# A change to a kernel

A Trainium2 kernel in Tile. Each change is traced through the code before it is run; then its result is given, and at the end why.

## The inputs

From the reference program:

~~~python
D_MODEL = 2048
BATCH = 1
SEQ = 256
DEPTH = 2
N_EVEN = (DEPTH + 1) // 2
N_ODD = DEPTH // 2
A_HEADS = 8
A_DK = 128
A_DV = 128
A_QK = A_HEADS * A_DK
A_WIDTH = A_HEADS * A_DV
B_HEADS = 8
B_DK = 128
B_DV = 128
B_QK = B_HEADS * B_DK
B_WIDTH = B_HEADS * B_DV
CONV_K = 4
CHUNK = 64
EVEN_IN = 2 * A_QK + 2 * A_WIDTH + 2 * B_QK + 2 * B_WIDTH + 2 * B_HEADS
EVEN_OUT = A_WIDTH + B_WIDTH
C_HEADS = 16
C_GROUPS = 4
C_HPG = C_HEADS // C_GROUPS
C_DK = 128
C_DV = 128
C_Q = C_HEADS * C_DK
C_KV = C_GROUPS * C_DK
CMP_LEN = 32
CMP_STRIDE = 16
SEL_BLOCK = 64
N_SEL = 8
WINDOW = 512
Q_BLOCK = 128
SEL_Q_BLOCK = 64
SEL_FORCE = 1e4
ODD_IN = C_Q + 6 * C_KV + 3 * C_HEADS
ODD_OUT = C_HEADS * C_DV
D_FF = -(-8 * D_MODEL // (3 * 256)) * 256
NORM_EPS = 1e-6
NEG_INF = -1e30
kernel_name = 'hybrid_hgrn2_gdn_nsa_sandwich'
_drawn_inputs = setup_inputs
def setup_inputs(seed: int = 0) -> dict:
    key = jax.random.key(seed)
    ks = jax.random.split(key, 20)
    f32 = jnp.float32
    nrm = lambda k, shape: jax.random.normal(k, shape, f32)
    w = lambda k, shape, fan_in: nrm(k, shape) * fan_in ** -0.5
    dt = jnp.exp(jax.random.uniform(ks[6], (N_EVEN, B_HEADS), f32, np.log(1e-3), np.log(1e-1)))
    return {
        'x': nrm(ks[0], (BATCH, SEQ, D_MODEL)),
        'norm_g': 1.0 + 0.05 * nrm(ks[1], (DEPTH, 4, D_MODEL)),
        'ab_w_in': w(ks[2], (N_EVEN, D_MODEL, EVEN_IN), D_MODEL),
        'hgrn_lb_logits': 0.5 * nrm(ks[3], (N_EVEN, A_QK)),
        'gdn_conv_w': w(ks[4], (N_EVEN, CONV_K, 2 * B_QK + B_WIDTH), CONV_K),
        'gdn_a_log': jnp.log(jax.random.uniform(ks[5], (N_EVEN, B_HEADS), f32, 1.0, 16.0)),
        'gdn_dt_bias': dt + jnp.log(-jnp.expm1(-dt)),
        'hgrn_norm_g': 1.0 + 0.05 * nrm(ks[7], (N_EVEN, A_DV)),
        'gdn_norm_g': 1.0 + 0.05 * nrm(ks[8], (N_EVEN, B_DV)),
        'ab_w_out': w(ks[9], (N_EVEN, EVEN_OUT, D_MODEL), EVEN_OUT),
        'nsa_w_in': w(ks[10], (N_ODD, D_MODEL, ODD_IN), D_MODEL),
        'nsa_cmp_pos': 0.1 * nrm(ks[11], (N_ODD, 2, CMP_LEN, C_DK)),
        'nsa_cmp_w1': w(ks[12], (N_ODD, 2, CMP_LEN * C_DK, C_DK), CMP_LEN * C_DK),
        'nsa_cmp_w2': w(ks[13], (N_ODD, 2, C_DK, C_DK), C_DK),
        'nsa_w_out': w(ks[14], (N_ODD, ODD_OUT, D_MODEL), ODD_OUT),
        'ffn_w_gu': w(ks[15], (DEPTH, D_MODEL, 2 * D_FF), D_MODEL),
        'ffn_w_down': w(ks[16], (DEPTH, D_FF, D_MODEL), D_FF),
    }
def setup_inputs(seed=0):
    import zlib
    import numpy as np
    out = dict(_drawn_inputs(seed))
    spreads = {}
    factors = {}
    for name, (base, spread) in spreads.items():
        noise = np.random.default_rng([zlib.crc32(name.encode()), seed]).standard_normal(out[name].shape)
        drawn = base * np.exp(spread * noise) if base else spread * noise
        out[name] = __import__('jax').numpy.asarray(drawn.astype(out[name].dtype))
    for name, factor in factors.items():
        out[name] = (out[name] * factor).astype(out[name].dtype)
    return out
~~~

## The kernel

This version passes the check below. Parts that the changes do not touch are left out, as marked.

~~~python
import math
from contextlib import ExitStack
import numpy as np
import concourse.bass as bass
import concourse.tile as tile
from concourse import mybir
F32 = mybir.dt.float32
F32R = mybir.dt.float32r
I32 = mybir.dt.int32
U8 = mybir.dt.uint8
AF = mybir.ActivationFunctionType
OP = mybir.AluOpType
PSUM = bass.MemoryType.PSUM
DRAM = bass.MemoryType.DRAM
TABLES = {AF.Exp: "natural_log_exp_and_others", AF.Ln: "natural_log_exp_and_others",
          AF.Silu: "silu_and_others", AF.Sigmoid: "sigmoid_and_others"}
P = 128
T = 256
NT = T // P
D = 2048
DT = D // P
H = 8
D_FF = 5632
FT = D_FF // P
F_CUTS = (0, 15, 30, 44)
EPS = 1e-6
KC = 8
GRP = 4
NRAW = 4
NSPLIT = 9
LOOK = 6
AHEAD, MA, RA = 2, 2, 2
WARM = (1, 4, 10, 6)
SLACK = 0.0
SLACK_Q = -0.4
CH = KC * P
BIG = 1e30
NC_HEADS = 16
G = 4
HPG = 4
CMP_LEN = 32
CMP_STRIDE = 16
NCMP = (T - CMP_LEN) // CMP_STRIDE + 1
QSCALE = P ** -0.5
K0 = [0, 1, 2, 3, 8, 9, 10, 11, 12, 13, 4, 5, 14, 15, 6, 7]
LEVELS = (1, 2, 4, 8, 16, 32, 64)
C_ID, C_ONES, C_UC, C_UP, C_SF = range(5)
N_CONST = 5
B = 32
SMALL = [m for m in LEVELS if m < B]
class Clock:
    def __init__(self):
        self.at = dict(tensor=0.0, scalar=0.0, vector=0.0, gpsimd=0.0, sync=0.0)
        self.seen = {}
        self.chain = None
    @staticmethod
    def latency(a, b):
        if a == b == "tensor":
            return 0.0
        if a == "sync":
            return 2.0
        return 0.13 + 0.13 * (a == "tensor") + 0.15 * (b == "tensor")
    @staticmethod
    def span(ap):
        row = ap.ap[0][0]
        lo = ap.offset % row
        return lo, lo + 1 + sum((n - 1) * s for s, n in ap.ap[1:])
    def spend(self, engine, us, reads, writes):
        start = self.at[engine]
        spans = [(self.seen.setdefault(x.name, []), self.span(x), w) for xs, w in ((reads, False), (writes, True)) for x in xs]
        for seen, (lo, hi), write in spans:
            for lo1, hi1, end, by, wrote in seen:
                if lo < hi1 and lo1 < hi and (write or wrote):
                    start = max(start, end + self.latency(by, engine))
        end = self.at[engine] = start + us
        for seen, (lo, hi), write in spans:
            seen[:] = [e for e in seen if not (lo <= e[0] and e[1] <= hi and (write or (e[3] == engine and not e[4])))]
            seen.append((lo, hi, end, engine, write))
        if self.chain is not None:
            self.chain.ready = max(self.chain.ready, end + self.latency(engine, "tensor"))
    def wait(self, t):
        self.at["tensor"] = max(self.at["tensor"], t)
class Chain:
    def __init__(self, clock, steps):
        self.clock, self.steps, self.ready = clock, steps, clock.at["tensor"]
    def step(self):
        outer, self.clock.chain = self.clock.chain, self
        more = next(self.steps, "end") != "end"
        self.clock.chain = outer
        return more
class Timed:
    COST = dict(scalar=(0.1, 0.0009), vector=(0.06, 0.00105), gpsimd=(0.1, 0.0025))
    def __init__(self, engine, name, clock):
        self.engine, self.name, self.clock = engine, name, clock
    def enter(self, op, a, kw):
        if op == "dma_start":
            x, load = (kw["out"], True) if kw["out"].space != DRAM else (kw["in_"], False)
            self.clock.spend("sync", 0.1 + math.prod(x.shape[1:]) / 700, () if load else (x,), (x,) if load else ())
            return
        if op == "preload_act_table_set":
            self.clock.spend(self.name, 1.3, (), ())
            return
        aps = list(enumerate(a)) + list(kw.items())
        writes = [x for k, x in aps if k in (0, "out", "accum_out") and hasattr(x, "ap")]
        reads = [x for k, x in aps if k not in (0, "out", "accum_out") and hasattr(x, "ap")]
        n = math.prod(writes[0].shape[1:])
        if self.name == "tensor":
            passes = 2 if op == "transpose" else 1 if kw["rhs"].dtype == F32R else 4
            us = max(n * passes, 2 * writes[0].shape[0] * min(passes, 2)) / 2400
        else:
            fixed, each = self.COST[self.name]
            us = fixed + n * each * (1.6 if self.name == "gpsimd" and len(reads) < 2 else 1)
        self.clock.spend(self.name, us, reads, writes)
    def __getattr__(self, op):
        f = getattr(self.engine, op)
        def timed(*a, **kw):
            self.enter(op, a, kw)
            return f(*a, **kw)
        return timed
class TimedCore:
    def __init__(self, nc, clock):
        self.nc, self.clock = nc, clock
        for name in clock.at:
            setattr(self, name, Timed(getattr(nc, name), name, clock))
    def __getattr__(self, name):
        return getattr(self.nc, name)
class Weights:
    def __init__(self, nc, raw_pool, hi_pool, lo_pool):
        self.nc, self.raw_pool, self.hi_pool, self.lo_pool = nc, raw_pool, hi_pool, lo_pool
        self.loads = []
        self.items = []
        self.raw, self.there, self.parts = {}, {}, {}
        self.loaded = self.split = self.used = self.live = self.held = 0
    def add(self, src):
        kn, c = src.shape[1], src.shape[2]
        step = max(1, min(kn, CH // 2 // c, KC // 2))
        for k in range(0, kn, step):
            self.items.append((len(self.loads), k, min(step, kn - k), k + step >= kn))
        self.loads.append(src)
    def _load(self):
        src = self.loads[self.loaded]
        n = src.shape[1] * src.shape[2]
        raw = self.raw_pool.tile([P, CH], F32, name="raw", tag="raw")
        self.nc.sync.dma_start(out=raw[:, :n], in_=src.rearrange("p k c -> p (k c)"))
        self.raw[self.loaded], self.there[self.loaded] = raw, self.nc.clock.at["sync"] + 2.0
        self.loaded += 1
        self.live += 1
    def top_up(self, limit=NRAW):
        while self.loaded < len(self.loads) and self.live < limit:
            self._load()
    def _split(self):
        nc, i = self.nc, self.split
        ld, k, kn, last = self.items[i]
        while self.loaded <= ld:
            self._load()
        c = self.loads[ld].shape[2]
        w = self.raw[ld][:, k * c:(k + kn) * c]
        hi = self.hi_pool.tile([P, CH // 2], F32R, name="hi", tag="hi")[:, :kn * c]
        lo = self.lo_pool.tile([P, CH // 2], F32R, name="lo", tag="lo")[:, :kn * c]
        nc.scalar.copy(hi, w)
        nc.vector.tensor_sub(lo, w, hi.bitcast(F32))
        self.parts[i] = (hi, lo)
        self.held += 1
        if last:
            del self.raw[ld]
            self.live -= 1
        self.split += 1
        self.top_up()
    def prepare(self, n):
        while self.split < min(self.used + n, len(self.items)) and self.held < NSPLIT:
            ld = self.items[self.split][0]
            if self.there.get(ld, 1e9) > self.nc.clock.at["scalar"] + 0.5:
                break
            self._split()
    def take(self):
        i = self.used
        while self.split <= i:
            assert self.held < NSPLIT
            self._split()
        self.used += 1
        ld, k, kn, last = self.items[i]
        c = self.loads[ld].shape[2]
        hi, lo = self.parts.pop(i)
        return [(hi[:, j * c:(j + 1) * c], lo[:, j * c:(j + 1) * c]) for j in range(kn)]
    def free(self):
        self.held -= 1
def trunk(tc, I, out, depth=2, parts=("mix", "ffn")):
    clock = Clock()
    nc = TimedCore(tc.nc, clock)
    with ExitStack() as ctx:
        def pool(name, bufs, **kw):
            return ctx.enter_context(tc.tile_pool(name=name, bufs=bufs, **kw))
        cst = pool("cst", 1)
        big = pool("big", 1)
        W = Weights(nc, pool("wraw", NRAW), pool("whi", NSPLIT), pool("wlo", NSPLIT))
        ev = pool("ev", 2)
        psg = pool("psg", 4, space=PSUM)
        psx = pool("psx", 4, space=PSUM)
        ctx.enter_context(tc.manual_schedule())
        plan = []
        soon, queue = [], []
        S = {}
        def start(gens, steps):
            gens.append(Chain(clock, steps))
        def advance(gens, n, always=False):
            slack = SLACK if gens is soon else SLACK_Q
            for g in gens[:n]:
                if always:
                    clock.wait(g.ready - slack)
                if g.ready <= clock.at["tensor"] + slack and not g.step():
                    gens.remove(g)
        def tick():
            advance(soon, len(soon))
            advance(queue, 3)
        def flush(*lists):
            for gens in lists:
                while gens:
                    advance(gens, len(gens) if gens is soon else 3, always=True)
        def pause(n):
            for _ in range(n):
                yield
        def later(n, steps):
            yield from pause(n)
            yield from steps
        live = [0]
        spare, freed = set(), []
        held = {"g": 0, "u": 0}
        def grab(tag):
            while held[tag] >= 2:
                yield
            held[tag] += 1
        def drop(tag):
            held[tag] -= 1
        def ps_tile():
            while live[0] >= 4:
                assert soon
                advance(soon, len(soon), always=True)
            live[0] += 1
            if len(freed) > 3:
                clock.wait(freed.pop(0))
            return psg.tile([P, 2 * T], F32, name="ps", tag="ps")
        def ps_free(ps):
            if id(ps) in spare:
                spare.remove(id(ps))
            else:
                live[0] -= 1
                freed.append(clock.chain.ready if clock.chain else clock.at["vector"])
        px_uses = []
        def px(shape):
            x = psx.tile(shape, F32, name="px", tag="px")
            px_uses.append(clock.seen.setdefault(x[:].name, []))
            return x
        def after(*aps):
            for x in aps:
                lo, hi = clock.span(x)
                for lo1, hi1, end, by, wrote in clock.seen.get(x.name, ()):
                    if wrote and lo < hi1 and lo1 < hi:
                        clock.chain.ready = max(clock.chain.ready, end + clock.latency(by, "tensor"))
            yield
        def room(n):
            while True:
                t = max((e[2] + clock.latency(e[3], "tensor") for uses in px_uses[-4:][:n] for e in uses), default=0.0)
                if t <= clock.at["tensor"] + SLACK_Q:
                    return
                clock.chain.ready = max(clock.chain.ready, t)
                yield
        def call(f, *a):
            plan.append(lambda: f(*a))
        def products(src, xs, done, extra=False):
            kt, m = src.shape[1], src.shape[2]
            KH = KC // 2
# ... lines 272 to 329 left out
        def narrow_weights(src, raw, **kw):
            kt, m = src.shape[1], src.shape[2]
            ws = S["nw"] = [S["mx"].tile([P, kt // 2, 2, m], F32R, name="nw", bufs=2, **kw) for _ in range(2)]
            nc.gpsimd.dma_start(out=raw, in_=src)
            def steps():
                yield from pause(8)
                for i, w in enumerate(ws):
                    x = raw[:, i * kt // 2:(i + 1) * kt // 2]
                    nc.gpsimd.tensor_copy(w[:, :, 0], x)
                    yield
                    nc.gpsimd.tensor_sub(w[:, :, 1], x, w[:, :, 0].bitcast(F32))
                    S["split"] = i + 1
                    yield
# ... lines 343 to 345 left out
            def run():
                ps = px([P, 2 * T])
                spare.add(id(ps))
                while S["split"] < len(S["nw"]):
                    advance(queue, 3, always=True)
                for k in range(kt):
                    w = S["nw"][2 * k // kt][:, k % (kt // 2)]
                    nc.tensor.matmul(ps[:2 * m], lhsT=w.rearrange("p a m -> p (a m)"), rhs=xs(k),
                                     start=k == 0, stop=k == kt - 1)
                    W.prepare(LOOK)
                    tick()
                start(soon, done(ps))
# ... lines 358 to 381 left out
        h = big.tile([P, DT, T], F32, name="h")
        ng = cst.tile([P, 8, DT], F32, name="ng")
        cm = cst.tile([P, N_CONST, P], F32, name="cm")
        mk = cst.tile([P, len(SMALL), B], U8, name="mk")
        idb = cst.tile([P, B], F32, name="idb")
        def load_inputs():
            use_table(AF.Ln)
            z, p = ev.tile([P, T], F32, name="z", tag="sq"), px([P, 2 * T])
            nc.vector.memset(z, 0.0)
            for _ in range(WARM[3]):
                nc.tensor.matmul(p[:, :T], lhsT=z[:, :P], rhs=z, start=True, stop=True)
            nc.sync.dma_start(out=ng, in_=I["ng"])
            for k in range(0, DT, 2):
                nc.sync.dma_start(out=h[:, k:k + 2], in_=I["x"][:, k:k + 2])
                W.top_up(1 + k // 2)
            nc.sync.dma_start(out=cm, in_=I["cm"])
        ident, ones = cm[:, C_ID], cm[:, C_ONES]
        tables = [None]
        def use_table(func):
            if TABLES[func] != tables[0]:
                tables[0] = TABLES[func]
                nc.scalar.preload_act_table_set(tables[0])
        def act(out, in_, func, **kw):
            use_table(func)
            nc.scalar.activation(out, in_, func, **kw)
        def evac(ps, dst, scale=None, m=P):
            c = ev.tile([P, T], F32, name="c", tag="c")
            nc.scalar.copy(c[:m], ps[:m, T:])
            if scale is None:
                nc.vector.tensor_add(dst, c[:m], ps[:m, :T])
            else:
                nc.vector.tensor_add(c[:m], c[:m], ps[:m, :T])
                nc.vector.tensor_mul(dst, c[:m], scale[:m])
            ps_free(ps)
        def split(x, src, scale=None):
            hi, lo = x[..., :T], x[..., T:]
            if scale is None:
                nc.scalar.copy(hi, src)
                nc.vector.tensor_sub(lo, src, hi.bitcast(F32))
            else:
                nc.scalar.activation(hi, src, AF.Copy, scale=scale)
                nc.vector.scalar_tensor_tensor(lo, src, scale, hi.bitcast(F32), op0=OP.mult, op1=OP.subtract)
        eps = cst.tile([P, 1], F32, name="eps")
        nc.gpsimd.memset(eps, EPS)
        def rsqrt(y, src, scale, tag):
            shape = list(y.shape)
            v = ev.tile(shape, F32, name="rv", tag="rv" + tag)
            t = ev.tile(shape, F32, name="rt", tag="rt" + tag)
            act(y, src, AF.Ln, scale=scale, bias=eps)
            act(y, y, AF.Exp, scale=-0.5)
            nc.vector.tensor_scalar(v, src, scale, EPS, op0=OP.mult, op1=OP.add)
            nc.vector.scalar_tensor_tensor(t, v, -0.5, y, op0=OP.mult, op1=OP.mult)
            nc.vector.tensor_mul(t, t, y)
            nc.vector.scalar_tensor_tensor(y, t, 1.5, y, op0=OP.add, op1=OP.mult)
        class Sum:
            def __init__(self):
                self.acc = ev.tile([P, T], F32, name="acc", tag="acc", bufs=1)
                self.n = 0
                self.last = None
            def add(self, src, eng=nc.gpsimd):
                if self.n == 0:
                    nc.scalar.activation(self.acc, src, AF.Square)
                else:
                    sq = ev.tile([P, T], F32, name="sq", tag="sq")
                    nc.scalar.activation(sq, src, AF.Square)
                    if self.n == DT - 1:
                        self.last = sq
                    else:
                        eng.tensor_add(self.acc, self.acc, sq)
                self.n += 1
            def columns(self, p, src, first):
                for t in range(NT):
                    nc.tensor.matmul(p[:, T + t:T + t + 1], lhsT=src[:, t * P:(t + 1) * P], rhs=ones[:, 0:1],
                                     start=first and t == 0, stop=not first and t == NT - 1)
            def rows(self, p, rc):
                for t in range(NT):
                    nc.tensor.matmul(p[:, t * P:(t + 1) * P], lhsT=rc[:, t:t + 1].to_broadcast([P, P]), rhs=ident,
                                     start=True, stop=True)
            def rstd(self):
                p = px([P, 2 * T])
                self.columns(p, self.acc, True)
                self.columns(p, self.last, False)
                rc = ev.tile([P, NT], F32, name="rc", tag="rc")
                yield
                rsqrt(rc, p[:, T:T + NT], 1.0 / D, "n")
                yield
                yield
                self.rows(p, rc)
                self.r = rc, p[:, :T]
        class Operand:
            def __init__(self, j):
                self.xs = big.tile([P, DT, 2 * T], F32R, name="xs", tag="xs")
                self.sum, self.n, self.m, self.j, self.r = Sum(), 0, 0, j, None
            def __call__(self, k):
                while self.n < min(k + AHEAD, DT):
                    n = self.n
                    if n == 0:
                        scaled(0)
                        residual(0)
                        self.m = self.a = 1
                    while self.m < min(n + (MA if self.m < 3 else 5), DT):
                        scaled(self.m)
                        self.m += 1
                    split(self.xs[:, n], h[:, n], ng[:, self.j, n:n + 1])
                    if n == 0 and "m" in S:
                        nc.scalar.copy(S["m"][2], S["m"][1])
                    while self.a < min(n + RA, DT):
                        residual(self.a)
                        self.a += 1
# ... lines 491 to 496 left out
            def rstd(self):
                yield
                yield from self.sum.rstd()
                rc, p = self.sum.r
                r = ev.tile([P, T], F32, name="rn", tag="rn", bufs=1)
                nc.scalar.copy(r, p)
                self.r = rc, r
        def scaled(k):
            if "m" in S:
                m, p, r = S["m"]
                if k < 3:
                    nc.vector.tensor_mul(m[:, k], m[:, k], p)
                else:
                    nc.gpsimd.tensor_mul(m[:, k], m[:, k], r)
        def residual(k):
            if "m" in S:
                nc.vector.tensor_add(h[:, k], h[:, k], S["m"][0][:, k])
        def X(k):
            return S["x"](k)
        def ready():
            while S["x"].r is None:
                yield
        def row():
            return S["x"].r[1]
        def col():
            return S["x"].r[0]
        def new_operand(j):
            S["x"] = Operand(j)
        def warm(p, n):
            for _ in range(n):
                nc.tensor.matmul(p, lhsT=S["idle"][:, 0, :P], rhs=S["idle"][:, 0], start=True, stop=True)
        def end_of_sum(j, first):
# ... lines 529 to 537 left out
            sq = ev.tile([P, T], F32, name="sq", tag="sq")
# ... lines 539 to 541 left out
            rc = ev.tile([P, NT], F32, name="rc", tag="rc")
# ... lines 543 to 548 left out
            S["m"] = S["mt"], p[:, :T], ev.tile([P, T], F32, name="rn", tag="rn", bufs=1)
        def start_sum():
            S["mt"] = big.tile([P, DT, T], F32, name="m", tag="m")
            S["ms"] = Sum()
        def m_done(n, j, first=True, last=True):
            def steps(ps):
# ... lines 555 to 557 left out
                else:
                    t = ev.tile([P, T], F32, name="t", tag="t", bufs=1)
# ... lines 560 to 567 left out
        def out_proj(wide, src, j):
            call(start_sum)
            OS = lambda k: S["os"](k)
            group(wide, OS, [m_done(n, j) for n in range(GRP)], lead=3)
            for n in range(GRP, DT):
                if n < DT - 1:
                    products(src[n], OS, m_done(n, j))
                else:
                    call(use_table, AF.Ln)
                    products(src[n], OS, None)
            call(end_of_sum, j, True)
        def ffn(layer):
            gu, dn = I[f"gu{layer}"], I[f"dn{layer}"]
            A = lambda k: S["act"][:, k]
            def new_act():
                flush(soon)
                S["act"] = S["idle"] = big.tile([P, DT, 2 * T], F32R, name="os", tag="os")
            def gate_done(f):
                def steps(ps):
                    yield from ready()
                    r = row()
                    yield from grab("g")
                    g = S["g", f] = ev.tile([P, T], F32, name="g", tag="g")
                    evac(ps, g, r)
                    yield
                    act(g, g, AF.Silu)
                    yield
                return steps
            def up_done(f, dst):
                def steps(ps):
# ... lines 598 to 600 left out
                    u = ev.tile([P, T], F32, name="u", tag="u")
# ... lines 602 to 632 left out
        def four(ap):
            return ap[:, None, :].to_broadcast([P, 4, P])
        def head_norm(on, dst, g):
            mx = S["mx"]
            ss = mx.tile([P, 4], F32, name="ss", tag="ss", bufs=2)
            rs = mx.tile([P, 4], F32, name="rs", tag="rs", bufs=2)
            for i in range(4):
                junk = ev.tile([P, T], F32, name="sq", tag="sq")
# ... lines 641 to 654 left out
        def four_b(ap):
            return ap[:, None, :].to_broadcast([P, 4, B])
        DIAGONAL = [slice(b, b + B) for b in range(0, P, B)]
        def blocks(m):
            return [(slice(b, b + m), slice(b + m, b + 2 * m)) for b in range(0, P, 2 * m)]
        def open_pool(name):
            S["mctx"] = ExitStack()
            S["mx"] = S["mctx"].enter_context(tc.tile_pool(name=name, bufs=1))
        def close_pool():
            S.pop("mctx").close()
        def even_mixer():
            w = I["w0"]
            E = {}
            def setup():
# ... lines 669 to 671 left out
                E["ar"] = big.tile([P, DT, T], F32, name="ar", tag="m")
                os = E["os"] = S["idle"] = big.tile([P, DT, 2 * T], F32R, name="os", tag="os")
                def operand(k):
                    if ("os", K0[k]) not in E:
                        flush(queue, soon)
                    return os[:, K0[k]]
                S["os"] = operand
                E["small"] = small = mx.tile([P, 64], F32, name="small")
# ... lines 680 to 682 left out
                E["cw"] = mx.tile([P, 24, 4], F32, name="cw")
                nc.gpsimd.dma_start(out=E["cw"], in_=I["cw"])
                E["vi"] = mx.tile([P, NT, H * P], F32, name="vi")
                narrow_weights(I["wba"], E["ar"][:, DT - 1].rearrange("p (k m) -> p k m", m=16), tag="oT")
            def view(i):
                return E["ar"][:, 2 * i:2 * i + 2].rearrange("p a (b c) -> p (a b) c", b=2)
            def w2tile(shape):
                return S["mx"].tile(shape, F32, name="w2", tag="w2", bufs=4)
            def scalars(ps):
# ... lines 692 to 698 left out
                ba = ev.tile([P, T], F32, name="u", tag="u")
# ... lines 700 to 714 left out
                bn = mx.tile([P, NT, 16], F32, name="bn")
# ... lines 716 to 720 left out
                E["beta"] = beta = mx.tile([P, H, NT], F32, name="beta")
                E["ld"] = ld = mx.tile([P, NT, H], F32, name="ld")
                lt = mx.tile([P, NT, H], F32, name="lt")
# ... lines 724 to 746 left out
                E["gcol"] = gcol = mx.tile([P, H, NT], F32, name="gcol")
                E["eb"] = eb = mx.tile([P, H], F32, name="eb")
                E["ea"] = ea = mx.tile([P, 2, H], F32, name="ea")
# ... lines 750 to 755 left out
            def gdn_done(p, hh, j, n):
                def steps(ps):
                    if ("cv", p) not in E:
                        E["cv", p] = S["mx"].tile([P, 2, 3, T], F32, name="a6", tag="a6", bufs=3)
# ... lines 760 to 763 left out
                    z = ev.tile([P, 3 + T], F32, name="z", tag="g")
# ... lines 765 to 778 left out
            def gdn_mix(p):
# ... lines 780 to 803 left out
                sl = mx.tile([P, 8], F32, name="sl", tag="sl", bufs=2)
                rl = mx.tile([P, 2, 2, NT], F32, name="rl", tag="rl", bufs=2)
# ... lines 806 to 818 left out
                cl = mx.tile([P, 5, 2, NT], F32, name="cl", tag="cl", bufs=2)
# ... lines 820 to 936 left out
            def v_done(b):
                def steps(pss):
                    rc = col()
                    for t, ps in enumerate(pss):
                        nc.scalar.activation(E["vi"][:, t, b * 4 * P:(b + 1) * 4 * P], ps, AF.Copy, scale=rc[:, t:t + 1])
                        ps_free(ps)
                    yield
                return steps
            def hgrn_done(p, hh, j):
                def steps(ps):
                    if ("qf", p) not in E:
                        E["qf", p] = S["mx"].tile([P, 3, 2, T], F32, name="a6", tag="a6", bufs=3)
                    evac(ps, E["qf", p][:, j, hh], row())
                    if hh == 1 and j == 0:
                        start(queue, hgrn_mix(p))
                    yield
                return steps
            def hgrn_mix(p):
# ... lines 955 to 966 left out
                ab = S["mx"].tile([P, 4, B], F32, name="ab", tag="ab", bufs=2)
# ... lines 968 to 1032 left out
            def finish(on, h0, g, flag=None):
                if h0 < H:
                    o = E["vi"][:, :, h0 * P:(h0 + 2) * P]
                else:
                    o = S["mx"].tile([P, 2, T], F32, name="oT", tag="oT", bufs=2)
                yield from head_norm(on, o, g)
                E[flag] = False
                E["o", h0] = o
            def gate_done(h0, i):
                def steps(ps):
                    if i == 0:
# ... lines 1044 to 1046 left out
                        E["gs", h0] = S["mx"].tile([P, 2, T], F32, name="gs", tag="gs", bufs=2)
# ... lines 1048 to 1068 left out
            def gdn_proj(p):
                for hh in range(2):
                    for j, blk in enumerate((40, 32, 48)):
                        n = blk + 2 * p + hh
                        if p > 0 or j == 2:
                            products(w[n], X, gdn_done(p, hh, j, n), extra=p + hh == 0)
            def hgrn_proj(p):
                for hh in range(2):
                    for j, blk in ((1, 8), (0, 0)):
                        products(w[blk + 2 * p + hh], X, hgrn_done(p, hh, j))
            def gates(h0):
                n0 = 24 + h0 if h0 < H else 56 + h0 - H
                for i in range(2):
                    products(w[n0 + i], X, gate_done(h0, i))
            def values(b):
                products_nat(I["wi"][b], X, v_done(b))
# ... lines 1085 to 1088 left out
        def odd_mixer():
            w = I["w1"]
            E = {}
            SEG = ((0, 128), (128, 144), (144, 272), (272, 288), (288, 544), (544, 800))
            def setup():
# ... lines 1094 to 1096 left out
                ar = big.tile([P, DT, T], F32, name="ar", tag="m")
                E["vs"] = ar[:, 0:8].rearrange("p (a t b) c -> p a t (b c)", a=2, t=NT)
                E["bias"] = ar[:, 8:16].rearrange("p (i b) c -> p i (b c)", i=2)
                tmp = big.tile([P, 2 * DT, T], F32, name="tmp", tag="os")
# ... lines 1101 to 1103 left out
                E["ds"] = mx.tile([P, 2, 400], F32, name="ds")
                nc.gpsimd.dma_start(out=E["ds"], in_=I["ds"])
                E["sm"] = mx.tile([P, 1 + 2 * CMP_LEN], F32, name="sm")
                nc.gpsimd.dma_start(out=E["sm"], in_=I["sm"])
                E["w2"] = mx.tile([P, 2, P], F32, name="w2c")
                nc.gpsimd.dma_start(out=E["w2"], in_=I["cw2"])
                E["hid"] = mx.tile([P, 2, G, NCMP], F32, name="hid")
                E["kcmp"] = mx.tile([P, G, 16], F32, name="kcmp")
                E["vcmp"] = mx.tile([16, G, P], F32, name="vcmp")
                E["rq"] = mx.tile([P, T], F32, name="rq")
                E["gt"] = mx.tile([P, NC_HEADS, 6], F32, name="gt")
# ... lines 1115 to 1119 left out
            def c_done(a, g):
                def steps(ps):
                    yield from ready()
                    evac(ps, E["kc"][:, a, g], row())
                    E["c", a] = E["c", a] + 1
                return steps
            def load_compress(i):
                nc.gpsimd.dma_start(out=E["cw"][i % 4], in_=I["cw1"][i // 4][:, i % 4 * KC:(i % 4 + 1) * KC])
# ... lines 1128 to 1157 left out
            def second(a, ph):
                hid, w2, kcmp, vcmp = E["hid"], E["w2"], E["kcmp"], E["vcmp"]
                if a == 0:
                    kv = ph[:, 64:64 + G * NCMP]
                    nc.tensor.matmul(kv, lhsT=w2[:, 0], rhs=hid[:, 0], start=True, stop=True)
                    nc.vector.tensor_copy(kcmp[:, :, 0:NCMP], kv.rearrange("p (g j) -> p g j", g=G))
                else:
                    pv = px([P, G, P])
                    for g in range(G):
                        nc.tensor.matmul(pv[:NCMP, g], lhsT=hid[:, 1, g], rhs=w2[:, 1], start=True, stop=True)
                    nc.scalar.copy(vcmp[:NCMP], pv[:NCMP])
                yield
            def gl_done(ps):
# ... lines 1171 to 1174 left out
                gl = ev.tile([P, T], F32, name="u", tag="u")
# ... lines 1176 to 1182 left out
                gn = S["mx"].tile([P, NT, 48], F32, name="gn")
# ... lines 1184 to 1190 left out
            def v_done(a):
                def steps(pss):
                    rc = col()
                    for t, ps in enumerate(pss):
                        nc.scalar.activation(E["vs"][:, a, t], ps, AF.Copy, scale=rc[:, t:t + 1])
                        ps_free(ps)
                    yield
                return steps
            def start_heads():
                flush(soon, queue)
                os = E["os"] = S["idle"] = big.tile([P, DT, 2 * T], F32R, name="os", tag="os")
                def operand(k):
                    if ("os", k) not in E:
                        flush(queue, soon)
                    return os[:, k]
                S["os"] = operand
            def ks_done(g):
                def steps(ps):
                    kk = E["kk", g] = S["mx"].tile([P, 528], F32, name="kk", tag="kk", bufs=2)
                    yield from grab("u")
                    kt = ev.tile([P, T], F32, name="u", tag="u")
                    evac(ps, kt, row())
                    yield
                    nc.gpsimd.tensor_copy(kk[:, 0:P], kt[:, P:])
                    nc.gpsimd.tensor_copy(kk[:, P:2 * P], kt[:, :P])
                    nc.gpsimd.tensor_copy(kk[:, 256:272], E["kcmp"][:, g])
                    drop("u")
                    yield
                return steps
            def kw_done(g):
                def steps(ps):
                    evac(ps, E["kk", g][:, 272:528], row())
                    yield
                return steps
            def q_done(g, pair, i):
                def steps(ps):
                    if i == 0:
                        E["q", g, pair] = S["mx"].tile([P, 2, T], F32, name="q", tag="q", bufs=2)
                    evac(ps, E["q", g, pair][:, i], E["rq"])
                    if i == 0:
                        start(queue, attend(g, pair))
                    else:
                        E["two", g, pair] = True
                    yield
                return steps
            def attend(g, pair):
                mx, kk, q, gt = S["mx"], E["kk", g], E["q", g, pair], E["gt"]
                vs, vcmp, os = E["vs"], E["vcmp"], E["os"]
                pt0 = mx.tile([P, 2, 2, T], F32, name="pt0", tag="pt0", bufs=2)
                pt1 = mx.tile([P, 2, 2, P], F32, name="pt1", tag="pt1", bufs=2)
                ptc = mx.tile([16, 2, T], F32, name="ptc", tag="ptc", bufs=2)
                h0 = HPG * g + 2 * pair
                def bias_of(i):
                    b = E["bias"][:, i, 0:800]
                    nc.gpsimd.tensor_scalar(b, E["ds"].rearrange("p a b -> p (a b)"),
                                            -2.0 ** (-8.0 * (h0 + i + 1) / NC_HEADS), None, op0=OP.mult)
                    return b
                def scores(i):
                    p0 = px([P, 2 * T])
                    nc.tensor.matmul(p0[:, 0:272], lhsT=q[:, i, 0:P], rhs=kk[:, 128:400], start=True, stop=True)
                    nc.tensor.matmul(p0[:, 272:288], lhsT=q[:, i, P:], rhs=kk[:, 256:272], start=True, stop=True)
                    p1 = px([P, 2 * T])
                    nc.tensor.matmul(p1[:, 0:256], lhsT=q[:, i, P:], rhs=kk[:, 0:256], start=True, stop=True)
                    nc.tensor.matmul(p1[:, 256:512], lhsT=q[:, i, P:], rhs=kk[:, 272:528], start=True, stop=True)
                    return p0, p1
                def head(i):
# ... lines 1257 to 1261 left out
                    sc = mx.tile([P, 800], F32, name="sc", tag="sc", bufs=2)
                    st = mx.tile([P, 3, 6], F32, name="st", tag="st", bufs=2)
# ... lines 1264 to 1326 left out
        def write_out():
            m, p, r = S["m"]
            nc.scalar.copy(r, p)
            def some(eng, row, k0, k1):
                eng.tensor_mul(m[:, k0:k1], m[:, k0:k1], row[:, None, :].to_broadcast([P, k1 - k0, T]))
                eng.tensor_add(h[:, k0:k1], h[:, k0:k1], m[:, k0:k1])
                nc.sync.dma_start(out=out[:, k0:k1], in_=h[:, k0:k1])
            for i in range(6):
                some(nc.vector, p, 2 * i, min(2 * i + 2, DT - 5))
                if i < 5:
                    some(nc.gpsimd, r, DT - 5 + i, DT - 4 + i)
# ... lines 1338 to 1361 left out
def _distances():
    t = np.arange(P)[:, None]
    tri = t - np.arange(P)[None, :]
    full = tri + P
    end = np.arange(16)[None, :] * CMP_STRIDE + CMP_LEN - 1
    c0, c1 = t - end, t + P - end
    d = np.concatenate([tri, c0, tri, c1, tri, full, full, tri], 1).astype(np.float32)
    d[d < 0] = BIG
    for c in (128 + NCMP, 272 + NCMP):
        d[:, c] = BIG
    return np.ascontiguousarray(d.reshape(P, 2, 400))
def _tiles(w):
    k, n = w.shape
    return np.ascontiguousarray(w.reshape(k // P, P, n // P, P).transpose(2, 1, 0, 3))
def _wide(w, c):
    k, n = w.shape
    return np.ascontiguousarray(w.reshape(k // P, P, n // c, c).transpose(2, 1, 0, 3))
# ... lines 1379 to 1415 left out
def kernel(**inputs):
# ... lines 1417 to 1420 left out
    aps = {k: nc.dram_tensor("in_" + k, v.shape, mybir.dt.from_np(v.dtype), kind="ExternalInput").ap()
           for k, v in arrays.items()}
    out = nc.dram_tensor("out_h", (P, DT, T), F32, kind="ExternalOutput").ap()
# ... lines 1424 to 1429 left out
~~~

## The check

Each version is built for the chip and then run in the instruction-level simulator with its race detector on. The run must end, and the outputs must be finite and agree with the reference within bounds. A version can fail by a data race, a semaphore race, a deadlock, NaN or inf, wrong values, a read of memory that it has not written, or a refusal by the build. The simulator fills memory that was never written with NaN and refuses most reads of bytes that still belong to an earlier tile. Tile gives a tile its slot at its first write; tiles of one tag take their slots in the order in which the code first writes them, while other ready work may be reordered; a deadlock over slots is found when the kernel is built.

## Change 1, to the kernel above

~~~diff
--- before.py
+++ after.py
@@ -29,7 +29,7 @@
 NRAW = 4
 NSPLIT = 9
 LOOK = 6
-AHEAD, MA, RA = 2, 2, 2
+AHEAD, MA, RA = 3, 3, 3
 WARM = (1, 4, 10, 6)
 SLACK = 0.0
 SLACK_Q = -0.4
~~~

### Trace

1. The diff has one hunk. The line `AHEAD, MA, RA = 2, 2, 2` becomes `3, 3, 3`. No shape, tag, bank or buffer count changes. The constants are read, in printed lines, only in `Operand.__call__`: `AHEAD` bounds how many k-slices are split ahead, `MA` how far `scaled` runs over the `m` tile, and `RA` how far `residual` runs over `h`. The tiles involved are `xs` (tag "xs"), `m` (tag "m"), `h`, the PSUM slice `p[:, :T]` and the row tile `r` (tag "rn", bufs=1).

2. AHEAD. `while self.n < min(k + AHEAD, DT)`: call k=0 now makes trips n=0,1,2 where it made n=0,1. A middle call, k=7, makes only n=9. At k=13 the bound is 16, so n=15 is made; k=14 and k=15 make none. Every slice index stays at or below 15. Does a matmul lose its operand? Slice k is always split by the time call k returns, since k+3 > k. `xs` holds all DT slices, so no slot pressure arises. This hunk value only moves work earlier.

3. RA. Trip n=0 sets `self.a = 1` after `residual(0)`, then `while self.a < min(n + RA, DT)` runs `residual(1)` and `residual(2)`. At n=1 it runs `residual(3)`, and at n=13 it runs `residual(15)`. `split` of slice n needs `residual(n)` first: at n=1, slice 1 is done, and at n=15, slice 15 was done at n=13. Does a residual overtake its `scaled`? That needs the `m` counter to be ahead of `a`; the next step counts it.

4. MA, old values, for an operand with `"m" in S`. Trip n=0: `scaled(0)`, m=1. The bound is `n + (MA if self.m < 3 else 5)` = 2, so `scaled(1)` runs and m=2; 2<2 is false and the loop stops. Then come `split` and `nc.scalar.copy(S["m"][2], S["m"][1])`. Trip n=1: m=2, bound 3, `scaled(2)`, m=3; the bound becomes 1+5=6, so `scaled(3)`, `scaled(4)`, `scaled(5)`. The first use of slice 3 therefore comes after the copy of trip 0.

5. MA, new value 3. Trip n=0: `scaled(0)`, m=1. Bound 3: `scaled(1)`, m=2. 2<3: `scaled(2)`, m=3. The condition is evaluated again with `self.m < 3` now false, so the bound is 0+5=5. 3<5: `scaled(3)`, m=4. 4<5: `scaled(4)`, m=5. 5<5 stops. Residuals up to 2 thus have their scaled slices, which closes the question of step 3. But slices 3 and 4 were reached in trip 0.

6. What do `scaled(3)` and `scaled(4)` read? For k<3 the code is `nc.vector.tensor_mul(m[:, k], m[:, k], p)`; otherwise `nc.gpsimd.tensor_mul(m[:, k], m[:, k], r)`. GpSimd cannot read PSUM, as the Trainium skill's PSUM page says, which fits `r` being an SBUF copy of `p`. Who writes `r`? `end_of_sum` makes it in its last statement: `S["m"] = S["mt"], p[:, :T], ev.tile([P, T], F32, name="rn", tag="rn", bufs=1)`. That expression binds a new tile with no write, and the next line is `def start_sum`. The other writers are the copy in `__call__` under `if n == 0 and "m" in S` and the one in `write_out`.

7. Could an earlier write to tag "rn" serve? `Operand.rstd` also makes an "rn" tile and writes it with `nc.scalar.copy(r, p)`, but that is a different tile of the same single slot, and its data is the previous operand's row. The new `r` gets its slot at its own first write, the copy issued after `split(self.xs[:, n], ...)`. In trip 0 the two GpSimd multiplies precede that copy in program order. Dependency tracking makes the copy wait for those reads, so it cannot order the write before them.

8. Is the path reached? The first operand is built before any `end_of_sum`, so there `scaled` does nothing. With depth 2 and parts "mix" and "ffn", `out_proj` calls `end_of_sum`, which sets `S["m"]`, and the following operand's first call enters trip 0 with it. Lines 491 to 496, ending `__call__`, and most of `end_of_sum` are left out; they follow the copy or precede the creation of `r`, so neither can fill it in between.

9. Forecast: `AHEAD` and `RA` should be harmless. `MA`=3 lets the loop cross m=3 within trip 0, so `r` is read before its first write on every schedule. It should be met first as a read of a tile that was never written; NaN would be only a later form of the same fault.

Verdict before the run: it reads memory that it has not written, or goes out of bounds (chance of passing: 3 in 100).

### Result

The version read memory that it had not written, or went out of bounds.

~~~text
RuntimeError: Attempt to read data for sbuf tensor rn_7376 (id: 1142) accessed memory that's potentially conflicting with
  - rn_485 (line 501, 
~~~

## Trying a fix

Step 7 found this fault: `rn_7376` is the unwritten row from `end_of_sum`, read by `scaled(3)`. `rn_485`, line 501, is the `Operand.rstd` tile still owning the single slot. The message is cut there. The repair must put the row copy before trip 0's `scaled` loop.

~~~diff
--- before.py
+++ after.py
@@ -479,4 +479,6 @@
                         scaled(0)
                         residual(0)
+                        if "m" in S:
+                            nc.scalar.copy(S["m"][2], S["m"][1])
                         self.m = self.a = 1
                     while self.m < min(n + (MA if self.m < 3 else 5), DT):
@@ -484,6 +486,4 @@
                         self.m += 1
                     split(self.xs[:, n], h[:, n], ng[:, self.j, n:n + 1])
-                    if n == 0 and "m" in S:
-                        nc.scalar.copy(S["m"][2], S["m"][1])
                     while self.a < min(n + RA, DT):
                         residual(self.a)
~~~

The copy now takes the "rn" slot before the GpSimd multiplies of slices 3 and 4, and all three constants stay at 3. Nothing between its old and new places yields, so no other user of the slot moves across it. No tile is added. The remaining risk is a slot or order dependence in left-out lines 491 to 496, where the slices now arrive one call earlier; that seems small. Chance of passing: 86 in 100.

The patched version passed the check.

The run confirms that writing the row before the `scaled` loop removes the refused read with all three constants at 3; the patched version was not run on a chip. The patch cures the fault. It gives up `split` of slice 0 going ahead of the copy on ScalarE. The cause's "must put the row copy before trip 0's `scaled` loop" is too strong: before `scaled(3)` is enough, and capping trip 0's bound at 3 would also mend it.

## Why change 1 failed

The rule comes from the check's text: most reads of bytes that still belong to an earlier tile are refused, as this one was, and a tile gets its slot at its first write. A new "rn" tile therefore has to be written before the code reads it. Before the change, trip 0 stopped at m=2, so the copy preceded `scaled(3)`.

A chip would be harmed, by the code's order (not run): slices 3 and 4 would be multiplied by whatever the slot holds, probably the older row, not the new normalisation.

The trace in hindsight. Step 5 decided it, with steps 6 and 7. The message shows a refused read of one "rn" tile against another; it is cut before it names the reading line, and the patched run bears out that line. Step 3's "That needs the `m` counter to be ahead of `a`" is the wrong way round as an answer to its question: a residual overtakes its `scaled` when `m` is not ahead of `a`. Step 8 touched left-out lines of `end_of_sum` and `__call__`, but placed them by their position before `r` is created or after the copy. The patched version keeps all three constants at 3 and passes, which bears out step 2 on AHEAD and steps 3, 5 and 9 on RA. The clearing of RA=3 holds only together with MA=3, and no run shows RA=3 by itself. No second fault appeared.

To carry over. When a look-ahead constant is raised in a loop whose bound changes with its own counter, recount the first trip and check that each tile it now reads is written earlier in the code's order, in that trip or before it. Check coupled constants, such as MA and RA here, together.
